# A change to a kernel

A Trainium2 kernel in raw Bass. Each change is traced through the code before it is run; then its result is given, and at the end why.

## The inputs

From the reference program:

~~~python
D_MODEL = 1024
BATCH = 1
SEQ = 512
DEPTH = 2
CHUNK = 64
Q_BLOCK = 128
D_FF = 2816
EPS = 1e-6
ROPE_BASE = 10000.0
ROPE_DIM = 32
MLA_HEADS = 8
MLA_Q_RANK = 256
MLA_KV_RANK = 128
MLA_NOPE = 64
MLA_ROPE = ROPE_DIM
MLA_V = 64
GLA_HEADS = 4
GLA_DK = 32
GLA_DV = 64
GLA_GATE_RANK = 16
GLA_TAU = 16.0
RET_HEADS = 4
RET_DK = ROPE_DIM
RET_DV = 64
MLA_WIDTH = MLA_HEADS * MLA_V
GLA_WIDTH = GLA_HEADS * GLA_DV
RET_WIDTH = RET_HEADS * RET_DV
MIX_WIDTH = MLA_WIDTH + GLA_WIDTH + RET_WIDTH
IN_SPLITS = (
    MLA_Q_RANK, MLA_KV_RANK, MLA_ROPE,
    GLA_HEADS * GLA_DK, GLA_HEADS * GLA_DK, GLA_WIDTH,
    GLA_GATE_RANK, GLA_WIDTH,
    RET_HEADS * RET_DK, RET_HEADS * RET_DK, RET_WIDTH,
    RET_WIDTH,
)
D_IN = sum(IN_SPLITS)
kernel_name = "hybrid_mla_gla_retention_macaron"
_drawn_inputs = setup_inputs
def setup_inputs(seed: int = 0) -> dict:
    key = jax.random.key(seed)
    ks = jax.random.split(key, 24)
    f32 = jnp.float32
    nrm = lambda k, shape, fan_in: jax.random.normal(k, shape, f32) * (fan_in ** -0.5)
    gain = lambda k, n: 1.0 + 0.02 * jax.random.normal(k, (DEPTH, n), f32)
    x = jax.random.normal(ks[0], (BATCH, SEQ, D_MODEL), f32)
    offset = jax.random.randint(ks[1], (BATCH, 1), 0, SEQ, dtype=jnp.int32)
    positions = offset + jnp.arange(SEQ, dtype=jnp.int32)[None, :]
    return {
        "x": x,
        "positions": positions,
        "ffn1_pre_g": gain(ks[2], D_MODEL),
        "ffn1_post_g": gain(ks[3], D_MODEL),
        "ffn1_w_gate": nrm(ks[4], (DEPTH, D_MODEL, D_FF), D_MODEL),
        "ffn1_w_up": nrm(ks[5], (DEPTH, D_MODEL, D_FF), D_MODEL),
        "ffn1_w_down": nrm(ks[6], (DEPTH, D_FF, D_MODEL), D_FF),
        "mix_pre_g": gain(ks[7], D_MODEL),
        "mix_post_g": gain(ks[8], D_MODEL),
        "w_in": nrm(ks[9], (DEPTH, D_MODEL, D_IN), D_MODEL),
        "mla_q_norm_g": gain(ks[10], MLA_Q_RANK),
        "mla_w_q_up": nrm(ks[11], (DEPTH, MLA_Q_RANK, MLA_HEADS * (MLA_NOPE + MLA_ROPE)), MLA_Q_RANK),
        "mla_kv_norm_g": gain(ks[12], MLA_KV_RANK),
        "mla_w_kv_up": nrm(ks[13], (DEPTH, MLA_KV_RANK, MLA_HEADS * (MLA_NOPE + MLA_V)), MLA_KV_RANK),
        "gla_w_gate_up": nrm(ks[14], (DEPTH, GLA_GATE_RANK, GLA_HEADS * GLA_DK), GLA_GATE_RANK),
        "gla_b_gate": 0.1 * jax.random.normal(ks[15], (DEPTH, GLA_HEADS * GLA_DK), f32),
        "gla_norm_g": gain(ks[16], GLA_DV),
        "ret_norm_g": gain(ks[17], RET_DV),
        "w_out": nrm(ks[18], (DEPTH, MIX_WIDTH, D_MODEL), MIX_WIDTH),
        "ffn2_pre_g": gain(ks[19], D_MODEL),
        "ffn2_post_g": gain(ks[20], D_MODEL),
        "ffn2_w_gate": nrm(ks[21], (DEPTH, D_MODEL, D_FF), D_MODEL),
        "ffn2_w_up": nrm(ks[22], (DEPTH, D_MODEL, D_FF), D_MODEL),
        "ffn2_w_down": nrm(ks[23], (DEPTH, D_FF, D_MODEL), D_FF),
    }
def setup_inputs(seed=0):
    import zlib
    import numpy as np
    out = dict(_drawn_inputs(seed))
    spreads = {}
    factors = {'mla_q_norm_g': 8.0,
     'mla_kv_norm_g': 7.035,
     'gla_norm_g': 14.664,
     'ret_norm_g': 15.744,
     'ffn2_pre_g': 3.818,
     'ffn2_post_g': 5.538}
    for name, (base, spread) in spreads.items():
        noise = np.random.default_rng([zlib.crc32(name.encode()), seed]).standard_normal(out[name].shape)
        drawn = base * np.exp(spread * noise) if base else spread * noise
        out[name] = __import__('jax').numpy.asarray(drawn.astype(out[name].dtype))
    for name, factor in factors.items():
        out[name] = (out[name] * factor).astype(out[name].dtype)
    return out
~~~

## The kernel

This version passes the check below. Parts that the changes do not touch are left out, as marked.

~~~python
from contextlib import ExitStack
import concourse.bass as bass
from concourse import mybir
ALU = mybir.AluOpType
ACT = mybir.ActivationFunctionType
F32 = mybir.dt.float32
F32R = mybir.dt.float32r
I32 = mybir.dt.int32
AX_X = mybir.AxisListType.X
P = 128
SEQ = 512
D = 1024
DT = D // P
DEPTH = 2
FF = 2816
FT = FF // P
CHUNK = 64
NCHUNK = SEQ // CHUNK
BLK = SEQ // P
EPS = 1e-6
TAU = 16.0
HEADS = 8
NOPE, ROPE, DV = 64, 32, 64
# ... lines 24 to 26 left out
GV = GH * DV
GATE_RANK = 16
MASKED = -3.0e38
FFN_PAIRS = FT + FT // 2
IN_PAIRS, OUT_PAIRS = 8, 4
# ... lines 32 to 37 stand in the diff
G_Q, G_KV, G_GLA, G_RET = 48, 50, 51, 52
GAINS = 53
C_ID = 0
# ... lines 41 to 44 left out
C_QDEC = C_LOW + CHUNK
C_KDEC = C_QDEC + CHUNK
C_CDEC = C_KDEC + CHUNK
# ... lines 48 to 54 stand in the diff
C2 = 0.0019350051879882812
C3 = TWO_PI - C1 - C2
ROUND = 12582912.0
DVE_STEPS = 158
ACT_STEPS = 2
def hybrid_trunk(nc, x_in, positions, stream, gains_in, w_q_up, w_kv_up, w_gate_up, b_gate, consts, out):
    ctx = ExitStack()
    with ctx:
        def sb(name, shape, dt=F32, stack=ctx):
            return stack.enter_context(nc.sbuf_tensor(name, shape, dt))
        per_layer, ahead = {}, {}
        def sem(name, times, before=0):
            made = ctx.enter_context(nc.semaphore(name))
            per_layer[made], ahead[made] = times, before
            return made
        def counter(layer):
            def due(semaphore, n):
                return layer * per_layer[semaphore] + n + ahead[semaphore]
            return due
        ps = ctx.enter_context(nc.psum_tensor("ps", [P, 8, 512], F32))
        x = sb("x", [P, DT, SEQ])
        xH = sb("xH", [P, DT, SEQ], F32R)
        xL = sb("xL", [P, DT, SEQ], F32R)
        raw = sb("raw", [P, 2, 2 * SLAB])
# ... lines 79 to 86 stand in the diff
        sq = sb("sq", [P, 2, SEQ])
        acc = sb("acc", [P, SEQ])
        ident = sb("ident", [P, P])
        ones = sb("ones", [P, 1])
        ones_row = sb("ones_row", [P, P])
        gains_all = sb("gains_all", [P, DEPTH, GAINS])
        gains = sb("gains", [P, GAINS])
        mean = sb("mean", [P, 32])
# ... lines 95 to 101 left out
        share = sb("share", [P, 2])
        with ExitStack() as hidden:
            hH = sb("hH", [P, FT, SEQ], F32R, hidden)
            hL = sb("hL", [P, FT, SEQ], F32R, hidden)
        mq = sb("mq", [P, 2, SEQ])
        ckv = sb("ckv", [P, SEQ])
        krgg = sb("krgg", [P, SEQ])
        gq = sb("gq", [P, SEQ])
        gk = sb("gk", [P, SEQ])
        rq = sb("rq", [P, SEQ])
# ... lines 112 to 118 stand in the diff
        wkv = sb("wkv", [P, HEADS * (NOPE + DV)])
        wgu = sb("wgu", [P, GH * DK])
        bias = sb("bias", [P, GH * DK])
        const = sb("const", [P, CONSTS])
        zg = sb("zg", [P, SEQ])
        eb = sb("eb", [P, SEQ])
        enb = sb("enb", [P, SEQ])
# ... lines 126 to 151 left out
        landed = [sem(f"pair_landed{i}", 16 * PAIRS // 2) for i in range(2)]
        wH_ready = sem("wH_ready", PAIRS)
# ... lines 154 to 173 stand in the diff
        hH_ready = sem("hH_ready", 2 * FT)
        hL_ready = sem("hL_ready", 2 * FT)
        dve_step = sem("dve_step", DVE_STEPS)
# ... lines 177 to 215 left out
        mixL_ready = sem("mixL_ready", 8)
# ... lines 217 to 230 left out
        turn_kept = sem("turn_kept", HEADS * BLK)
        head_done = sem("head_done", HEADS)
# ... lines 233 to 243 stand in the diff
                    sp.wait_ge(wL_ready, 2 * m + (slot - 1))
                    sp.dma_start(raw[:, slot, :], stream[2 * m + slot]).then_inc(landed[slot], 16)
            for n, k in enumerate(X_ORDER):
                sp.wait_ge(x_ready, ahead[x_ready] + DEPTH * per_layer[x_ready] - DT + n + 1)
                sp.dma_start(out[:, k, :], x[:, k, :]).then_inc(out_stored, 16)
            sp.wait_ge(out_stored, 16 * DT)
        @block.tensor
        def _(pe):
# ... lines 252 to 281 stand in the diff
                    for c in range(BLK):
                        last = mm(ps[:, bank, c * P:(c + 1) * P], rstd[:, c:c + 1].broadcast_to([P, P]), ident[:],
                                  start=True, stop=True)
                    last.then_inc(spread_ready, 1)
                def down_pair(p, slot, moving, first, last_pair):
                    pe.wait_ge(wH_ready, due(wH_ready, p + 1))
                    pe.wait_ge(wL_ready, due(wL_ready, p + 1))
                    for d in F_ORDER:
                        for j in range(2):
                            at = j * SLAB + d * P
                            h, l = moving[j]
                            last = three(ps[:, d, :], WH[:, slot, at:at + P], WL[:, slot, at:at + P], h, l,
                                         first and j == 0, last_pair and j == 1)
                        if last_pair and d != F_ORDER[-1]:
                            last.then_inc(f_ready, 1)
# ... lines 297 to 312 stand in the diff
                        pe.wait_ge(hL_ready, due(hL_ready, FT * f_stage + f + 2))
                        return [(hH[:, f + a, :], hL[:, f + a, :]) for a in range(2)]
                    for j in range(2):
                        down_pair(base + FT + j, (slot + j) % 2, hidden(j, 2 * j), j == 0, False)
                    with pe.Fori(1, FT // 4) as m:
                        for j in range(2):
                            down_pair(base + FT + 2 * m + j, (slot + j) % 2, hidden(j, 4 * m + 2 * j), False, False)
# ... lines 320 to 328 stand in the diff
                    def pair(i, banks, **kw):
                        tiles_pair(base + i, (slot + i) % 2, banks, **kw)
                    def values_pair(i, banks):
                        s = (slot + i) % 2
                        pe.wait_ge(wH_ready, due(wH_ready, base + i + 1))
                        pe.wait_ge(wL_ready, due(wL_ready, base + i + 1))
                        for b in range(BLK):
                            dst = ps[:, banks[b // 2], (b % 2) * GV:(b % 2 + 1) * GV]
                            for k in range(DT):
                                at, tok = k * GV, slice(b * P, (b + 1) * P)
                                mm(dst, xH[:, k, tok], WH[:, s, at:at + GV], start=k == 0, stop=False)
# ... lines 340 to 355 stand in the diff
                        last = mm(dst, ones_row[QK:QK + 1, :], bias[QK:QK + 1, :], start=False, stop=True)
                    last.then_inc(z_ready, 1)
                    values_pair(4, (2, 3))
                    pe.wait_ge(latent_sq, due(latent_sq, 3))
                    for c in range(BLK):
                        tok = slice(c * P, (c + 1) * P)
                        mm(ps[:, 6, c:c + 1], sq[:, 0, tok], ones[:], start=True, stop=False)
                        mm(ps[:, 6, c:c + 1], sq[:, 1, tok], ones[:], start=False, stop=True)
                        last = mm(ps[:, 6, 4 + c:5 + c], acc[:, tok], ones[:], start=True, stop=True)
                    last.then_inc(col_ready, 1)
# ... lines 366 to 374 left out
                    pe.wait_ge(rstd_ready, due(rstd_ready, norm + 2))
# ... lines 376 to 379 left out
                    last.then_inc(spread_ready, 1)
                    pair(7, (2, 3))
                    mm(ps[:, 5, :], rot, rq[:], start=True, stop=True).then_inc(rot_ready, 1)
                    pe.wait_ge(in_kept, due(in_kept, 10))
                    mm(ps[:, 0, :], rot, rk[:], start=True, stop=True).then_inc(rot_ready, 1)
                    mm(ps[0:QK, 1, :], rot[NOPE:QK, 0:QK], krgg[NOPE:QK, :], start=True, stop=True).then_inc(rot_ready, 1)
# ... lines 386 to 396 left out
                    for b in range(BLK):
                        banks = (4, 5) if b % 2 == 0 else (2, 3)
# ... lines 399 to 417 left out
                    def gr_values(b):
                        pe.wait_ge(gr_ready, due(gr_ready, b + 1))
                        for kind, (attn, state) in enumerate(((attn_g, s_gla), (attn_r, s_ret))):
                            for h in range(GH):
                                rows = slice(DV * (h % 2), DV * (h % 2 + 1))
                                bank = 2 * kind + h // 2
# ... lines 424 to 464 left out
                    def make_k(h):
# ... lines 466 to 469 left out
                        at = h * (NOPE + DV)
# ... lines 471 to 477 left out
                    for t in range(4):
                        for c in range(BLK):
                            for h in range(2):
                                at = t * 8 + 2 * c + h
# ... lines 482 to 534 left out
                    pe.wait_ge(mixL_ready, due(mixL_ready, 8))
# ... lines 536 to 544 left out
        def _(act):
            af = nc.scalar.activation
            steps = [0]
            with act.Fori(0, DEPTH) as layer:
                due = counter(layer)
                steps[0] = 0
                def link(instruction):
# ... lines 552 to 558 stand in the diff
                    af(WH[:, slot, :], raw[:, slot, :], ACT.Copy).then_inc(wH_ready, 1)
                def high_at(p):
                    high(p, p // 2, p % 2)
                def split_x(stage, p):
# ... lines 563 to 622 stand in the diff
                    act.dma_start(cos[:].bitcast(I32), positions.partition_broadcast(P)).then_inc(mix_landed, 16)
                    act.dma_start(wq[:, 0, :], w_q_up[layer, 0]).then_inc(mix_landed, 16)
                    act.dma_start(wq[:, 1, :], w_q_up[layer, 1]).then_inc(mix_landed, 16)
                    act.dma_start(wkv[:], w_kv_up[layer]).then_inc(mix_landed, 16)
                    high_at(base + 2)
                    high_at(base + 3)
                    act.wait_ge(angle_ready, due(angle_ready, 1))
                    af(cos[:], sin[:], ACT.Sin, scale=0.5).then_inc(sine_ready, 1)
                    act.wait_ge(sine_ready, due(sine_ready, 1))
                    af(sin[:], sin[:], ACT.Sin).then_inc(sine_ready, 1)
                    act.wait_ge(in_kept, due(in_kept, 3))
                    act.wait_ge(mean_ready, due(mean_ready, norm + 1))
                    for j in range(2):
                        af(sq[:, j, :], mq[:, j, :], ACT.Square).then_inc(latent_sq, 1)
                    af(acc[:], ckv[:], ACT.Square).then_inc(latent_sq, 1)
                    high_at(base + 4)
                    def keep_values(i):
                        banks = (2, 3) if i == 0 else (4, 5)
                        act.wait_ge(pair_done, due(pair_done, base + 5 + i))
                        for b in range(BLK):
                            last = af(v_tok[:, b, i * GV:(i + 1) * GV],
                                      ps[:, banks[b // 2], (b % 2) * GV:(b % 2 + 1) * GV], ACT.Copy,
                                      scale=rx_col[:, b:b + 1])
# ... lines 646 to 651 left out
                    af(kf[:], kf[:], ACT.Ln, bias=1.0).then_inc(soft_ready, 1)
# ... lines 653 to 655 left out
                    af(eb[:], ps[:, 7, :], ACT.Exp).then_inc(exp_ready, 1)
                    af(enb[:], ps[:, 7, :], ACT.Exp, scale=-1.0).then_inc(exp_ready, 1)
# ... lines 658 to 662 left out
                    for t in range(4):
                        act.wait_ge(in_kept, due(in_kept, 9 + t))
                        af(gates[t][:], gates[t][:], ACT.Silu).then_inc(gate_silu, 1)
# ... lines 666 to 668 left out
                    af(kt_gla[:].rearrange("p b f -> p (b f)"), ps[:, 6, :], ACT.Copy).then_inc(kt_kept, 1)
                    act.wait_ge(kt_psum, due(kt_psum, 2))
                    af(kt_ret[:].rearrange("p b f -> p (b f)"), ps[:, 7, :], ACT.Copy).then_inc(kt_kept, 1)
# ... lines 672 to 690 left out
                    def keep_q(h):
# ... lines 692 to 694 left out
                        af(qT[0:QK, h % 2, :], ps[0:QK, 0, :], ACT.Copy).then_inc(q_kept, 1)
                    def keep_k(h):
                        act.wait_ge(k_psum, due(k_psum, h + 1))
                        af(kT[0:NOPE, h % 2, :], ps[0:NOPE, 2, :], ACT.Copy).then_inc(k_kept, 1)
                    keep_q(0)
                    keep_k(0)
                    for t in range(4):
                        act.wait_ge(o_gated, due(o_gated, t + 1))
                        af(xH[:, 4 + t, :], o_tok[t][:], ACT.Copy).then_inc(mixH_ready, 1)
                    def exps(h, b):
                        n = h * BLK + b
                        width = (b + 1) * P
# ... lines 707 to 712 left out
                    def keep_turn(h, b):
# ... lines 714 to 717 left out
                        at = b * (b + 1) // 2 * P
                        af(probT[:, at:at + (b + 1) * P], ps[:, 5 + n % 2, 0:(b + 1) * P],
                           ACT.Copy).then_inc(turn_kept, 1)
                    for h in range(HEADS):
# ... lines 722 to 733 left out
                        if h % 2:
                            act.wait_ge(head_done, due(head_done, h + 1))
# ... lines 736 to 742 stand in the diff
        @block.vector
        def _(dve):
            tt, ts, stt = nc.vector.tensor_tensor, nc.vector.tensor_scalar, nc.vector.scalar_tensor_tensor
            steps = [0]
# ... lines 747 to 754 stand in the diff
                def link(instruction):
                    steps[0] += 1
                    instruction.then_inc(dve_step, 1)
                    dve.wait_ge(dve_step, due(dve_step, steps[0]))
                nc.vector.tensor_copy(gains[:], gains_all[:, bass.ds(layer, 1), :].rearrange("p a g -> p (a g)")).then_inc(gains_ready, 1)
                dve.wait_ge(gains_ready, due(gains_ready, 1))
                def lows(p, slot):
                    dve.wait_ge(wH_ready, due(wH_ready, p + 1))
# ... lines 763 to 779 stand in the diff
                    for j, dst in enumerate((gate, up)):
                        last = tt(dst[:], ps[:, banks[j], :], rstd_x[:], ALU.mult)
                    last.then_inc(gu_scaled, 1)
                    dve.wait_ge(silu_ready, due(silu_ready, n + 1))
# ... lines 784 to 846 stand in the diff
                    keep(1, mq[:, 1, :])
                    dve.wait_ge(pair_done, due(pair_done, base + 2))
                    keep(2, ckv)
                    keep(3, krgg, NOPE, QK + GATE_RANK)
                    dve.wait_ge(mix_landed, due(mix_landed, 16 * 7))
                    link(nc.vector.tensor_copy(sin[:], cos[:].bitcast(I32)))
                    link(ts(sin[:], sin[:], inv_freq, None, ALU.mult))
                    link(ts(cos[:], sin[:], 1.0 / TWO_PI, ROUND, ALU.mult, ALU.add))
                    link(ts(cos[:], cos[:], ROUND, None, ALU.subtract))
                    for c in (C1, C2, C3):
                        link(stt(sin[:], cos[:], -c, sin[:], ALU.mult, ALU.add))
                    ts(sin[:], sin[:], 3.1415925, -3.1415925, ALU.min, ALU.max).then_inc(angle_ready, 1)
                    dve.wait_ge(pair_done, due(pair_done, base + 3))
# ... lines 860 to 864 left out
                    ts(cos[:], cos[:], -2.0, 1.0, ALU.mult, ALU.add).then_inc(rope_ready, 1)
                    dve.wait_ge(pair_done, due(pair_done, base + 4))
# ... lines 867 to 869 left out
                    dve.wait_ge(col_ready, due(col_ready, norm + 2))
                    ts(mean[:, 0:BLK], ps[:, 6, 0:BLK], 1.0 / QR, EPS, ALU.mult, ALU.add)
                    ts(mean[:, BLK:2 * BLK], ps[:, 6, BLK:2 * BLK], 1.0 / KVR, EPS, ALU.mult, ALU.add).then_inc(mean_ready, 1)
                    dve.wait_ge(z_ready, due(z_ready, 1))
                    dve.wait_ge(soft_ready, due(soft_ready, 1))
                    stt(zg[:], ps[:, 7, :], 0.0, kf[:], ALU.min, ALU.subtract).then_inc(log_ready, 1)
# ... lines 876 to 879 left out
                    dve.wait_ge(spread_ready, due(spread_ready, norm + 2))
                    for j in range(2):
                        stt(mq[:, j, :], mq[:, j, :], gains[:, G_Q + j:G_Q + j + 1], ps[:, 6, :], ALU.mult,
                            ALU.mult).then_inc(latent_ready, 1)
                    stt(ckv[:], ckv[:], gains[:, G_KV:G_KV + 1], ps[:, 4, :], ALU.mult, ALU.mult).then_inc(latent_ready, 1)
                    dve.wait_ge(exp_ready, due(exp_ready, 3))
                    tt(kf[:], gk[:], enb[:], ALU.mult).then_inc(k_ready, 1)
                    tt(kb[:], gk[:], eb[:], ALU.mult).then_inc(k_ready, 1)
                    tt(zg[:], zg[:], gk[:], ALU.mult).then_inc(k_ready, 1)
# ... lines 889 to 920 left out
                    for b in range(BLK):
                        banks = (4, 5) if b % 2 == 0 else (2, 3)
                        dve.wait_ge(ds_ready, due(ds_ready, b + 1))
                        for c in range(2 if b < BLK - 1 else 1):
# ... lines 925 to 929 left out
                            else:
                                at = n * CHUNK + CHUNK - 1
# ... lines 932 to 966 left out
                    dve.wait_ge(spread_ready, due(spread_ready, norm + 3))
                    dve.wait_ge(gate_silu, due(gate_silu, 4))
                    dve.wait_ge(o_kept, due(o_kept, 4))
                    for t in range(4):
                        g = G_GLA if t < 2 else G_RET
                        link(stt(o_tok[t][:], o_tok[t][:], gains[:, g:g + 1], ps[:, 4 + t, :], ALU.mult, ALU.mult))
                        tt(o_tok[t][:], o_tok[t][:], gates[t][:], ALU.mult).then_inc(o_gated, 1)
                    for t in range(4):
                        dve.wait_ge(mixH_ready, due(mixH_ready, t + 1))
                        tt(xL[:, 4 + t, :], o_tok[t][:], xH[:, 4 + t, :].bitcast(F32), ALU.subtract).then_inc(mixL_ready, 1)
                    def tops(h, b):
                        n = h * BLK + b
                        width = (b + 1) * P
# ... lines 980 to 983 left out
                        ts(minus_top[:, n % 2:n % 2 + 1], top[:, n % 2:n % 2 + 1], -(QK ** -0.5), None,
                           ALU.mult).then_inc(top_ready, 1)
                    def probs(h, b):
# ... lines 987 to 990 left out
                        ts(pr, pr, share[:, n % 2:n % 2 + 1], None, ALU.mult).then_inc(prob_ready, 1)
                    for h in range(HEADS):
# ... lines 993 to 1002 left out
                        if h % 2:
                            dve.wait_ge(mixH_ready, due(mixH_ready, 4 + h // 2 + 1))
                            tt(xL[:, h // 2, :], ps[:, 7, :], xH[:, h // 2, :].bitcast(F32),
# ... lines 1006 to 1022 stand in the diff
                def power(norm, width):
                    pool.wait_ge(mean_ready, due(mean_ready, norm + 1))
                    nc.gpsimd.tensor_tensor(rstd[:, 0:width], mean[:, 0:width], minus_half[:, 0:width],
                                            ALU.pow).then_inc(rstd_ready, 1)
                split_x(0)
                power(0, 4)
# ... lines 1029 to 1035 stand in the diff
                pool.wait_ge(cleared, due(cleared, 1))
                power(3, 8)
                def queries(b):
# ... lines 1039 to 1054 left out
                pool.sem_inc(pool_passed)
                for j in range(2):
                    if j:
                        pool.wait_ge(kpe_copied, due(kpe_copied, 1))
                        pool.sem_inc(pool_passed)
                    nc.gpsimd.tensor_copy(kT[NOPE:QK, j, :], krgg[NOPE:QK, :]).then_inc(kpe_copied, 1)
                pool.wait_ge(kpe_copied, due(kpe_copied, 2))
                pool.sem_inc(pool_passed)
# ... lines 1063 to 1066 left out
def pack(np, inputs):
# ... lines 1068 to 1072 left out
    for l in range(DEPTH):
# ... lines 1074 to 1081 left out
        at = np.cumsum([0, 256, 128, 32, 128, 128, 256, 16, 256, 128, 128, 256, 256])
        mq, mkv, mkr, gq, gk, gv, gg, gr, rq, rk, rv, rg = (int(a) for a in at[:-1])
# ... lines 1084 to 1142 left out
~~~

## The check

Each version is built for the chip and then run in the instruction-level simulator with its race detector on. The run must end, and the outputs must be finite and agree with the reference within bounds. A version can fail by a data race, a semaphore race, a deadlock, NaN or inf, wrong values, a read of memory that it has not written, or a refusal by the build. The simulator fills memory that was never written with NaN and refuses most reads of bytes that still belong to an earlier tile.

## Change 1, to the kernel above

~~~diff
--- before.py
+++ after.py
@@ -32,6 +32,7 @@
 MIX_PAIRS = IN_PAIRS + OUT_PAIRS
 PAIRS = 2 * FFN_PAIRS + MIX_PAIRS
 SLAB = 8 * P
+SQUARES = 2 * DT - 1
 NORMS = 8
 G_PRE = (0, 16, 32)
 G_POST = (8, 24, 40)
@@ -48,7 +49,7 @@
 C_HSEL = C_CDEC + 1
 C_INV = C_HSEL + 2
 CONSTS = C_INV + 1
-X_ORDER = [1, 0, 2, 3, 4, 5, 6, 7]
+X_ORDER = [0, 1, 2, 3, 4, 5, 6, 7]
 F_ORDER = [4, 5, 6, 7, 0, 1, 2, 3]
 TWO_PI = 6.283185307179586
 C1 = 6.28125
@@ -79,8 +80,8 @@
         WH = sb("WH", [P, 2, 2 * SLAB], F32R)
         WL = sb("WL", [P, 2, 2 * SLAB], F32R)
         rstd_x = sb("rstd_x", [P, SEQ])
-        rstd_f = sb("rstd_f", [P, SEQ])
-        f0 = sb("f0", [P, SEQ])
+        f_last = sb("f_last", [P, SEQ])
+        gate3 = sb("gate3", [P, SEQ])
         gate = sb("gate", [P, SEQ])
         up = sb("up", [P, SEQ])
         xg = [gate, up]
@@ -112,7 +113,7 @@
         rk = sb("rk", [P, SEQ])
         o_tok = [gq, gk, rq, rk]
         v_tok = sb("v_tok", [P, BLK, 2 * GV])
-        gates = [gate, up, f0, rstd_f]
+        gates = [gate, up, f_last, gate3]
         cos = sb("cos", [P, SEQ])
         sin = sb("sin", [P, SEQ])
         wq = sb("wq", [P, 2, HEADS * QK])
@@ -154,20 +155,22 @@
         wL_ready = sem("wL_ready", PAIRS)
         pair_done = sem("pair_done", PAIRS, 2)
         start_landed = sem("start_landed", 0)
+        x_landed = [sem(f"x_landed{i}", 0) for i in range(4)]
         start_ready = sem("start_ready", 0)
         x_ready = sem("x_ready", 3 * DT, DT)
         gains_ready = sem("gains_ready", 1)
         xH_ready = sem("xH_ready", 3 * DT)
-        xL_ready = sem("xL_ready", 3 * DT)
+        xL0_ready = sem("xL0_ready", 3)
+        xL_ready = sem("xL_ready", 3 * (DT - 1))
         sq_ready = sem("sq_ready", 6 * DT)
-        sq_used = sem("sq_used", 6 * DT)
-        f0_ready = sem("f0_ready", 3)
+        sq_used = sem("sq_used", 3 * SQUARES)
+        f_last_kept = sem("f_last_kept", 3)
         f_ready = sem("f_ready", 3 * (DT - 1))
         col_ready = sem("col_ready", NORMS)
         mean_ready = sem("mean_ready", NORMS)
         rstd_ready = sem("rstd_ready", NORMS)
         spread_ready = sem("spread_ready", NORMS)
-        spread_kept = sem("spread_kept", 6)
+        spread_kept = sem("spread_kept", 3)
         gu_scaled = sem("gu_scaled", 2 * FT)
         silu_ready = sem("silu_ready", 2 * FT)
         h_ready = sem("h_ready", 2 * FT)
@@ -233,11 +236,15 @@
         block = ctx.enter_context(nc.Block())
         @block.sync
         def _(sp):
-            sp.dma_start(x[:], x_in).then_inc(start_landed, 16)
+            sp.dma_start(gains_all[:], gains_in.rearrange("l p g -> p l g")).then_inc(start_landed, 16)
+            sp.dma_start(raw[:, 0, :], stream[0]).then_inc(landed[0], 16)
+            for c in range(4):
+                sp.dma_start(x[:, 2 * c:2 * c + 2, :], x_in[:, 2 * c:2 * c + 2, :]).then_inc(x_landed[c], 16)
+            sp.dma_start(raw[:, 1, :], stream[1]).then_inc(landed[1], 16)
             sp.dma_start(ident[:], consts[:, C_ID:C_ID + P]).then_inc(start_landed, 16)
-            sp.dma_start(gains_all[:], gains_in.rearrange("l p g -> p l g")).then_inc(start_landed, 16)
-            for slot in range(2):
-                sp.dma_start(raw[:, slot, :], stream[slot]).then_inc(landed[slot], 16)
+            for c in range(4):
+                sp.wait_ge(x_landed[c], 16)
+                sp.sem_inc(x_ready, 2)
             with sp.Fori(1, DEPTH * PAIRS // 2) as m:
                 for slot in range(2):
                     sp.wait_ge(wH_ready, 2 * m + (slot - 1))
@@ -252,30 +259,47 @@
             mm = nc.tensor.matmul
             pe.sem_inc(pair_done, 2)
             pe.wait_ge(start_ready, 1)
-            pe.wait_ge(start_landed, 48)
+            pe.wait_ge(start_landed, 32)
             def three(dst, wh, wl, xh, xl, start, stop):
                 mm(dst, wh, xh, start=start, stop=False)
                 mm(dst, wh, xl, start=False, stop=False)
                 return mm(dst, wl, xh, start=False, stop=stop)
             with pe.Fori(0, DEPTH) as layer:
                 due = counter(layer)
-                def tiles_pair(p, slot, banks, widths=(P, P), split=None):
+                def first_pair(p, slot, banks, stage):
                     pe.wait_ge(wH_ready, due(wH_ready, p + 1))
                     pe.wait_ge(wL_ready, due(wL_ready, p + 1))
                     for n, k in enumerate(X_ORDER):
-                        if split is not None:
-                            pe.wait_ge(xH_ready, due(xH_ready, split + n + 1))
-                            pe.wait_ge(xL_ready, due(xL_ready, split + n + 1))
+                        pe.wait_ge(xH_ready, due(xH_ready, DT * stage + n + 1))
+                        for j in range(2):
+                            at = j * SLAB + k * P
+                            mm(ps[:, banks[j], :], WH[:, slot, at:at + P], xH[:, k, :], start=n == 0, stop=False)
+                            mm(ps[:, banks[j], :], WL[:, slot, at:at + P], xH[:, k, :], start=False, stop=False)
+                        if n == 0:
+                            pe.wait_ge(xL0_ready, due(xL0_ready, stage + 1))
+                        else:
+                            pe.wait_ge(xL_ready, due(xL_ready, (DT - 1) * stage + n))
+                        for j in range(2):
+                            at = j * SLAB + k * P
+                            last = mm(ps[:, banks[j], :], WH[:, slot, at:at + P], xL[:, k, :],
+                                      start=False, stop=n == DT - 1)
+                    last.then_inc(pair_done, 1)
+                def tiles_pair(p, slot, banks, widths=(P, P), spread_norm=None):
+                    pe.wait_ge(wH_ready, due(wH_ready, p + 1))
+                    pe.wait_ge(wL_ready, due(wL_ready, p + 1))
+                    for n, k in enumerate(X_ORDER):
+                        if n == DT // 2 and spread_norm is not None:
+                            spread(spread_norm, 7)
                         for j in range(2):
                             at = j * SLAB + k * P
                             last = three(ps[0:widths[j], banks[j], :], WH[:, slot, at:at + widths[j]],
                                          WL[:, slot, at:at + widths[j]], xH[:, k, :], xL[:, k, :],
                                          n == 0, n == DT - 1)
                     last.then_inc(pair_done, 1)
-                def columns(src, bank, squares):
+                def columns(bank, squares):
                     pe.wait_ge(sq_used, due(sq_used, squares))
                     for c in range(BLK):
-                        last = mm(ps[:, bank, c:c + 1], src[:, c * P:(c + 1) * P], ones[:], start=True, stop=True)
+                        last = mm(ps[:, bank, c:c + 1], acc[:, c * P:(c + 1) * P], ones[:], start=True, stop=True)
                     last.then_inc(col_ready, 1)
                 def spread(norm, bank):
                     pe.wait_ge(rstd_ready, due(rstd_ready, norm + 1))
@@ -297,16 +321,17 @@
                     last.then_inc(pair_done, 1)
                 def ffn(stage, f_stage, base, norm):
                     slot = base % 2
-                    for i in range(2):
-                        tiles_pair(base + i, (slot + i) % 2, (2 * i, 2 * i + 1),
-                                   split=DT * stage if i == 0 else None)
-                    columns(acc, 4, 2 * DT * stage + DT)
-                    spread(norm, 5)
-                    with pe.Fori(1, FT // 2) as i:
+                    first_pair(base, slot, (0, 1), stage)
+                    tiles_pair(base + 1, 1 - slot, (2, 3))
+                    columns(6, SQUARES * stage + DT)
+                    tiles_pair(base + 2, slot, (4, 5), spread_norm=norm)
+                    with pe.Fori(1, FT // 2 - 1) as i:
                         for j in range(2):
-                            pe.wait_ge(gu_scaled, due(gu_scaled, FT * f_stage + 2 * i + j - 1))
-                            tiles_pair(base + 2 * i + j, (slot + j) % 2, (2 * j, 2 * j + 1))
-                    pe.wait_ge(spread_kept, due(spread_kept, 2 * stage + 1))
+                            pe.wait_ge(gu_scaled, due(gu_scaled, FT * f_stage + 2 * i + j))
+                            tiles_pair(base + 2 * i + 1 + j, (slot + 1 + j) % 2, (2 * j, 2 * j + 1))
+                    pe.wait_ge(gu_scaled, due(gu_scaled, FT * (f_stage + 1) - 2))
+                    tiles_pair(base + FT - 1, 1 - slot, (0, 1))
+                    pe.wait_ge(spread_kept, due(spread_kept, stage + 1))
                     pe.wait_ge(gu_scaled, due(gu_scaled, FT * (f_stage + 1)))
                     def hidden(j, f):
                         pe.wait_ge(hH_ready, due(hH_ready, FT * f_stage + f + 2))
@@ -320,9 +345,17 @@
                     down_pair(base + FT + FT // 2 - 1, slot, hidden(0, FT - 2), False, True)
                     after(stage, norm + 1)
                 def after(stage, norm):
-                    pe.wait_ge(f0_ready, due(f0_ready, stage + 1))
-                    columns(acc, 0, 2 * DT * (stage + 1))
-                    spread(norm, 0)
+                    pe.wait_ge(f_last_kept, due(f_last_kept, stage + 1))
+                    pe.wait_ge(sq_used, due(sq_used, SQUARES * (stage + 1)))
+                    for c in range(BLK):
+                        mm(ps[:, 7, c:c + 1], acc[:, c * P:(c + 1) * P], ones[:], start=c == 0, stop=False,
+                           skip_group_check=True)
+                    pe.wait_ge(sq_ready, due(sq_ready, 2 * DT * (stage + 1)))
+                    for c in range(BLK):
+                        last = mm(ps[:, 7, c:c + 1], sq[:, 1, c * P:(c + 1) * P], ones[:], start=False, stop=True,
+                                  skip_group_check=True)
+                    last.then_inc(col_ready, 1)
+                    spread(norm, 7)
                 def mixer(base, norm):
                     stage = 1
                     slot = base % 2
@@ -340,16 +373,15 @@
                                 mm(dst, xH[:, k, tok], WL[:, s, at:at + GV], start=False, stop=False)
                                 last = mm(dst, xL[:, k, tok], WH[:, s, at:at + GV], start=False, stop=k == DT - 1)
                         last.then_inc(pair_done, 1)
-                    pair(0, (0, 1), split=DT * stage)
+                    first_pair(base, slot, (0, 1), stage)
                     pair(1, (2, 3), widths=(P, QK + GATE_RANK))
-                    columns(acc, 6, 2 * DT * stage + DT)
-                    spread(norm, 7)
-                    pair(2, (4, 5))
+                    columns(6, SQUARES * stage + DT)
+                    pair(2, (4, 5), spread_norm=norm)
                     pe.wait_ge(in_kept, due(in_kept, 2))
                     pair(3, (0, 1))
                     pe.wait_ge(in_kept, due(in_kept, 4))
                     pe.wait_ge(mix_landed, due(mix_landed, 16 * 7))
-                    pe.wait_ge(spread_kept, due(spread_kept, 3))
+                    pe.wait_ge(spread_kept, due(spread_kept, 2))
                     for b in range(BLK):
                         dst = ps[:, 7, b * P:(b + 1) * P]
                         mm(dst, krgg[QK:QK + GATE_RANK, b * P:(b + 1) * P], wgu[QK:QK + GATE_RANK, :], start=True, stop=False)
@@ -552,7 +584,6 @@
                     steps[0] += 1
                     instruction.then_inc(act_step, 1)
                     act.wait_ge(act_step, due(act_step, steps[0]))
-                act.wait_ge(gains_ready, due(gains_ready, 1))
                 def high(p, m, slot):
                     act.wait_ge(landed[slot], due(landed[slot], 16 * (m + 1)))
                     act.wait_ge(pair_done, due(pair_done, p - 1))
@@ -563,60 +594,64 @@
                     for n, k in enumerate(X_ORDER):
                         act.wait_ge(x_ready, due(x_ready, DT * stage + n + 1 - DT))
                         g = gains[:, G_PRE[stage] + k:G_PRE[stage] + k + 1]
-                        af(xH[:, k, :], x[:, k, :], ACT.Copy, scale=g)
-                        if n >= 2:
-                            act.wait_ge(xL_ready, due(xL_ready, DT * stage + n - 1))
-                        af(xg[n % 2][:], x[:, k, :], ACT.Copy, scale=g).then_inc(xH_ready, 1)
+                        last = af(xH[:, k, :], x[:, k, :], ACT.Copy, scale=g)
+                        if n:
+                            if n >= 3:
+                                act.wait_ge(xL_ready, due(xL_ready, (DT - 1) * stage + n - 2))
+                            last = af(xg[n % 2][:], x[:, k, :], ACT.Copy, scale=g)
+                        last.then_inc(xH_ready, 1)
                     high_at(p)
                     for n, k in enumerate(X_ORDER):
-                        square(2 * DT * stage + n, x[:, k, :])
-                def square(n, src):
+                        square(n, SQUARES * stage, x[:, k, :])
+                def square(n, used, src):
                     if n >= 2:
-                        act.wait_ge(sq_used, due(sq_used, n - 1))
+                        act.wait_ge(sq_used, due(sq_used, used + n - 1))
                     af(sq[:, n % 2, :], src, ACT.Square).then_inc(sq_ready, 1)
-                def keep_spread(norm, kept, dst, bank, scale):
+                def keep_spread(stage, norm):
                     act.wait_ge(spread_ready, due(spread_ready, norm + 1))
-                    af(dst[:], ps[:, bank, :], ACT.Copy, scale=scale).then_inc(spread_kept, 1)
+                    af(rstd_x[:], ps[:, 7, :], ACT.Copy).then_inc(spread_kept, 1)
                 def hidden(n, f):
                     act.wait_ge(gu_scaled, due(gu_scaled, n + 1))
                     af(gate[:], gate[:], ACT.Silu).then_inc(silu_ready, 1)
                     act.wait_ge(h_ready, due(h_ready, n + 1))
                     af(hH[:, f, :], up[:], ACT.Copy).then_inc(hH_ready, 1)
-                def after(stage, norm, scale, p):
+                def after(stage, p):
                     for n, d in enumerate(F_ORDER):
                         if n < DT - 1:
                             act.wait_ge(f_ready, due(f_ready, (DT - 1) * stage + n + 1))
                         else:
                             act.wait_ge(pair_done, due(pair_done, p + 1))
-                        square(2 * DT * stage + DT + n, ps[:, d, :])
-                    keep_spread(norm, 0, rstd_f, 0, scale)
+                        square(n, SQUARES * stage + DT, ps[:, d, :])
                 def ffn(stage, f_stage, base, norm):
+                    n0 = FT * f_stage
                     if stage == 0:
                         high_at(base)
+                        act.wait_ge(gains_ready, due(gains_ready, 1))
                     split_x(stage, base + 1)
-                    keep_spread(norm, 0, rstd_x, 5, 1.0)
                     high_at(base + 2)
-                    hidden(FT * f_stage, 0)
-                    slot = (base + 1) % 2
-                    with act.Fori(1, FT // 2) as i:
+                    high_at(base + 3)
+                    keep_spread(stage, norm)
+                    hidden(n0, 0)
+                    hidden(n0 + 1, 1)
+                    high_at(base + 4)
+                    hidden(n0 + 2, 2)
+                    with act.Fori(1, FT // 2 - 1) as i:
                         for j in range(2):
-                            f = 2 * i + j - 1
-                            p = base + 2 + f
-                            high(p, (base + 1 + j) // 2 + i, (base + 1 + j) % 2)
-                            hidden(FT * f_stage + f, f)
+                            f = 2 * i + 1 + j
+                            high(base + 2 + f, (base + 3 + j) // 2 + i, (base + 3 + j) % 2)
+                            hidden(n0 + f, f)
                     high_at(base + FT + 1)
-                    hidden(FT * (f_stage + 1) - 1, FT - 1)
+                    hidden(n0 + FT - 1, FT - 1)
                     with act.Fori(1, FT // 4) as m:
                         for j in range(2):
-                            p = base + FT + 2 * m + j
-                            high(p, (base + FT + j) // 2 + m, (base + FT + j) % 2)
+                            high(base + FT + 2 * m + j, (base + FT + j) // 2 + m, (base + FT + j) % 2)
                     high_at(base + FT + FT // 2 - 1)
                     if stage == 0:
                         high_at(base + FT + FT // 2)
-                    after(stage, norm + 1, 0.5, base + FFN_PAIRS - 1)
+                    after(stage, base + FFN_PAIRS - 1)
                 def mixer(base, norm):
                     split_x(1, base + 1)
-                    keep_spread(norm, 0, rstd_x, 7, 1.0)
+                    keep_spread(1, norm)
                     act.dma_start(const[:], consts).then_inc(mix_landed, 16)
                     act.dma_start(wgu[QK:QK + GATE_RANK, :], w_gate_up[layer]).then_inc(mix_landed, 16)
                     act.dma_start(bias[QK:QK + 1, :], b_gate[layer]).then_inc(mix_landed, 16)
@@ -736,7 +771,7 @@
                             af(xH[:, h // 2, :], ps[:, 7, :], ACT.Copy).then_inc(mixH_ready, 1)
                     for i in range(2, OUT_PAIRS + 1):
                         high_at(base + IN_PAIRS + i)
-                    after(1, norm + 3, 1.0, base + MIX_PAIRS - 1)
+                    after(1, base + MIX_PAIRS - 1)
                 ffn(0, 0, 0, 0)
                 mixer(FFN_PAIRS, 2)
                 ffn(2, 1, FFN_PAIRS + MIX_PAIRS, 6)
@@ -747,8 +782,7 @@
             nc.vector.memset(ones[:], 1.0)
             nc.vector.memset(ones_row[:], 1.0)
             nc.vector.memset(minus_half[:], -0.5).then_inc(start_ready, 1)
-            dve.wait_ge(start_landed, 48)
-            dve.sem_inc(x_ready, DT)
+            dve.wait_ge(start_landed, 32)
             with dve.Fori(0, DEPTH) as layer:
                 due = counter(layer)
                 steps[0] = 0
@@ -763,17 +797,21 @@
                     tt(WL[:, slot, :], raw[:, slot, :], WH[:, slot, :].bitcast(F32), ALU.subtract).then_inc(wL_ready, 1)
                 def low_at(p):
                     lows(p, p % 2)
-                def sum_squares(n0):
-                    for n in range(DT):
-                        dve.wait_ge(sq_ready, due(sq_ready, n0 + n + 1))
-                        if n:
-                            dve.wait_ge(sq_used, due(sq_used, n0 + n))
-                            tt(acc[:], acc[:], sq[:, (n0 + n) % 2, :], ALU.add).then_inc(sq_used, 1)
-                        else:
-                            nc.vector.tensor_copy(acc[:], sq[:, (n0 + n) % 2, :]).then_inc(sq_used, 1)
-                def mean_of(norm, bank, width):
+                def add_square(n, ready, used):
+                    dve.wait_ge(sq_ready, due(sq_ready, ready + n + 1))
+                    if n:
+                        dve.wait_ge(sq_used, due(sq_used, used + n))
+                        tt(acc[:], acc[:], sq[:, n % 2, :], ALU.add).then_inc(sq_used, 1)
+                    else:
+                        nc.vector.tensor_copy(acc[:], sq[:, 0, :]).then_inc(sq_used, 1)
+                def mean_of(norm, bank, scale, eps):
                     dve.wait_ge(col_ready, due(col_ready, norm + 1))
-                    ts(mean[:, 0:BLK], ps[:, bank, 0:BLK], 1.0 / width, EPS, ALU.mult, ALU.add).then_inc(mean_ready, 1)
+                    ts(mean[:, 0:BLK], ps[:, bank, 0:BLK], scale, eps, ALU.mult, ALU.add).then_inc(mean_ready, 1)
+                def low_first(stage):
+                    dve.wait_ge(xH_ready, due(xH_ready, DT * stage + 1))
+                    g = gains[:, G_PRE[stage]:G_PRE[stage] + 1]
+                    stt(xL[:, 0, :], x[:, 0, :], g, xH[:, 0, :].bitcast(F32), ALU.mult,
+                        ALU.subtract).then_inc(xL0_ready, 1)
                 def hidden(n, f, banks, first=False):
                     if not first:
                         dve.wait_ge(hL_ready, due(hL_ready, n))
@@ -784,63 +822,66 @@
                     tt(up[:], gate[:], up[:], ALU.mult).then_inc(h_ready, 1)
                     dve.wait_ge(hH_ready, due(hH_ready, n + 1))
                     tt(hL[:, f, :], up[:], hH[:, f, :].bitcast(F32), ALU.subtract).then_inc(hL_ready, 1)
-                def after(stage, norm, width):
-                    n0 = 2 * DT * stage + DT
-                    for n in range(DT):
-                        dve.wait_ge(sq_ready, due(sq_ready, n0 + n + 1))
-                        if n:
-                            dve.wait_ge(sq_used, due(sq_used, n0 + n))
-                            tt(acc[:], acc[:], sq[:, (n0 + n) % 2, :], ALU.add).then_inc(sq_used, 1)
-                        else:
-                            nc.vector.tensor_copy(acc[:], sq[:, (n0 + n) % 2, :]).then_inc(sq_used, 1)
-                        if F_ORDER[n] == 0:
-                            if stage == 1:
-                                dve.wait_ge(mixL_ready, due(mixL_ready, 8))
-                            nc.vector.tensor_copy(f0[:], ps[:, 0, :]).then_inc(f0_ready, 1)
-                    mean_of(norm, 0, D)
-                    dve.wait_ge(spread_kept, due(spread_kept, 2 * stage + 2))
+                def after(stage, norm, share):
+                    for n in range(DT - 1):
+                        add_square(n, 2 * DT * stage + DT, SQUARES * stage + DT)
+                        if F_ORDER[n] == 7:
+                            nc.vector.tensor_copy(f_last[:], ps[:, 7, :]).then_inc(f_last_kept, 1)
+                    mean_of(norm, 7, 1.0 / (D * share * share), EPS / (share * share))
+                    dve.wait_ge(spread_ready, due(spread_ready, norm + 1))
+                    link(nc.vector.tensor_copy(gate3[:], ps[:, 7, :]))
                     for n, k in enumerate(X_ORDER):
-                        src = f0[:] if k == 0 else ps[:, k, :]
-                        link(tt(acc[:], src, rstd_f[:], ALU.mult))
+                        src = f_last[:] if k == 7 else ps[:, k, :]
+                        link(tt(acc[:], src, gate3[:], ALU.mult))
                         g = G_POST[stage] + k
                         stt(x[:, k, :], acc[:], gains[:, g:g + 1], x[:, k, :], ALU.mult,
                             ALU.add).then_inc(x_ready, 1)
                         dve.wait_ge(x_ready, due(x_ready, DT * stage + n + 1))
+                        if n == 1 and stage < 2:
+                            low_first(stage + 1)
                 def ffn(stage, f_stage, base, norm):
                     n0 = FT * f_stage
                     if stage == 0:
                         low_at(base)
+                        low_first(0)
                     low_at(base + 1)
-                    sum_squares(2 * DT * stage)
-                    mean_of(norm, 4, D)
+                    for n in range(DT):
+                        add_square(n, 2 * DT * stage, SQUARES * stage)
                     low_at(base + 2)
-                    dve.wait_ge(spread_kept, due(spread_kept, 2 * stage + 1))
+                    mean_of(norm, 6, 1.0 / D, EPS)
+                    low_at(base + 3)
+                    dve.wait_ge(spread_kept, due(spread_kept, stage + 1))
                     hidden(n0, 0, (0, 1), first=True)
-                    with dve.Fori(1, FT // 2) as i:
+                    hidden(n0 + 1, 1, (2, 3))
+                    low_at(base + 4)
+                    dve.wait_ge(pair_done, due(pair_done, base + 3))
+                    hidden(n0 + 2, 2, (4, 5))
+                    with dve.Fori(1, FT // 2 - 1) as i:
                         for j in range(2):
-                            f = 2 * i + j - 1
-                            lows(base + 2 + f, (base + 1 + j) % 2)
+                            f = 2 * i + 1 + j
+                            lows(base + 2 + f, (base + 3 + j) % 2)
                             dve.wait_ge(pair_done, due(pair_done, base + f + 1))
-                            hidden(n0 + f, f, (2, 3) if j == 0 else (0, 1))
+                            hidden(n0 + f, f, (2 * j, 2 * j + 1))
                     low_at(base + FT + 1)
                     dve.wait_ge(pair_done, due(pair_done, base + FT))
-                    hidden(n0 + FT - 1, FT - 1, (2, 3))
+                    hidden(n0 + FT - 1, FT - 1, (0, 1))
                     with dve.Fori(1, FT // 4) as m:
                         for j in range(2):
                             lows(base + FT + 2 * m + j, (base + FT + j) % 2)
                     low_at(base + FT + FT // 2 - 1)
                     if stage == 0:
                         low_at(base + FT + FT // 2)
-                    after(stage, norm + 1, D)
+                    after(stage, norm + 1, 0.5)
                 def mixer(base, norm):
                     low_at(base + 1)
-                    sum_squares(2 * DT)
-                    mean_of(norm, 6, D)
+                    for n in range(DT):
+                        add_square(n, 2 * DT, SQUARES)
                     low_at(base + 2)
+                    mean_of(norm, 6, 1.0 / D, EPS)
                     low_at(base + 3)
                     def keep(bank, dst, r0=0, r1=P):
                         tt(dst[r0:r1], ps[r0:r1, bank, :], rstd_x[r0:r1, :], ALU.mult).then_inc(in_kept, 1)
-                    dve.wait_ge(spread_kept, due(spread_kept, 3))
+                    dve.wait_ge(spread_kept, due(spread_kept, 2))
                     nc.vector.tensor_copy(rx_col[:], rstd[:, 0:BLK])
                     dve.wait_ge(pair_done, due(pair_done, base + 1))
                     keep(0, mq[:, 0, :])
@@ -1006,17 +1047,18 @@
                                ALU.subtract).then_inc(mixL_ready, 1)
                     for i in range(OUT_PAIRS + 1):
                         low_at(base + IN_PAIRS + i)
-                    after(1, norm + 3, D)
+                    after(1, norm + 3, 1.0)
                 ffn(0, 0, 0, 0)
                 mixer(FFN_PAIRS, 2)
                 ffn(2, 1, FFN_PAIRS + MIX_PAIRS, 6)
+                print("STEPS", steps)
         @block.gpsimd
         def _(pool):
             pool.wait_ge(start_ready, 1)
             with pool.Fori(0, DEPTH) as layer:
                 due = counter(layer)
                 def split_x(stage):
-                    for n, k in enumerate(X_ORDER):
+                    for n, k in enumerate(X_ORDER[1:], 1):
                         pool.wait_ge(xH_ready, due(xH_ready, DT * stage + n + 1))
                         nc.gpsimd.tensor_tensor(xL[:, k, :], xg[n % 2][:], xH[:, k, :].bitcast(F32),
                                                 ALU.subtract).then_inc(xL_ready, 1)
@@ -1029,7 +1071,7 @@
                 power(1, 4)
                 split_x(1)
                 power(2, 4)
-                pool.wait_ge(spread_kept, due(spread_kept, 3))
+                pool.wait_ge(spread_kept, due(spread_kept, 2))
                 pool.sem_inc(pool_passed)
                 nc.gpsimd.memset(attn_g[:].rearrange("p h i -> p (h i)"), 0.0)
                 nc.gpsimd.memset(qx[:].rearrange("p a b h i -> p (a b h i)"), 0.0).then_inc(cleared, 1)
~~~

### Trace

1. The diff, in order.
- Constants: `SQUARES` = 15 is new; `X_ORDER` becomes 0..7 (it began 1, 0).
- Buffers: `rstd_f` and `f0` become `f_last` and `gate3`, also in `gates`.
- Semaphores: `x_landed[4]`, `xL0_ready` (3) and `f_last_kept` (3) are added; `xL_ready` becomes 21, `sq_used` 45, `spread_kept` 3. `DVE_STEPS` is untouched.
- SP: x loads in four pieces, and SP now increments `x_ready`.
- PE: new `first_pair`; `spread` inside `tiles_pair`; columns in banks 6 and 7; the first three FFN pairs use banks 0-5; new `after`.
- ACT: `split_x` makes no `xg` copy for tile 0; `keep_spread` is for `rstd_x` only; the FFN loop is shifted.
- DVE: `add_square`, `low_first`, a new `after` with one more `link`, the FFN shifted, a `print`.
- Pool: `split_x` starts at tile 1; one `spread_kept` target changes.

2. Start-up. `start_landed` now counts gains and ident only, so the target is 32, the full total. Each x piece has its own semaphore, which respects the Trainium skill's warning on DMAs that share one. SP adds 2 per piece: `x_ready` reaches 2, 4, 6, 8. ACT's first targets are n + 1 = 1..8, and tile k lies in piece k // 2, so each target covers its tile. DVE adds its own only after pairs that need all eight tiles. `landed[slot]` still receives 16 per slot. This closes.

3. Squares. For a stage the adds number 8 in `split_x` and 7 in `after`, 15 = `SQUARES`. Square n ≥ 2 waits for `used + n - 1`, the add that freed its slot. At n = 7 ACT waits for `used + 6` and writes `sq[:, 1]`; PE reads `sq[:, 1]` after `sq_ready` 16 * (stage + 1). No slot is overwritten early.

4. Column sums in bank 7. Is bank 7 still holding tile 7 of f? ACT squares it at n = 3 and DVE copies it to `f_last` after `add_square(3)`; PE waits for `f_last_kept`. The first matmul has `start=c == 0`, which clears the bits of the whole bank; columns 1..3 then find clear bits and overwrite, and the second round adds. That matches the PSUM rule in the Trainium skill. `gate3` is read from bank 7 after `spread_ready`. The sums come out right.

5. Scale. `1.0 / (D * share * share)` and `EPS / (share * share)` give, to the power -1/2, share times the rsqrt of the mean plus EPS. With share = 0.5 this is the former scale 0.5. Equal.

6. Tile 0's low part. `low_first(stage + 1)` waits for `xH_ready` 8 * (stage + 1) + 1, which ACT gives after `x_ready` for tile 0. DVE has already published that at n = 0, so no cycle arises. At n = 3 ACT rewrites `up` after `xL_ready` 7 * stage + 1, Pool's use of n = 1. Counts: 1 and 7 per stage, agreeing with 3 and 21.

7. PSUM reuse between `after` and the next `first_pair`. Question: are banks 0 and 1 free when `first_pair` begins? In DVE's `after(0, 1, 0.5)` the loop is `for n, k in enumerate(X_ORDER)` with `src = f_last[:] if k == 7 else ps[:, k, :]`.
- n = 0, k = 0: reads bank 0, links, the `stt` raises `x_ready` to its first value for stage 1.
- n = 1, k = 1: only now reads bank 1.
- n = 2: reads bank 2; n = 6 reads bank 6; n = 7 reads `f_last`.

ACT's `split_x(1, ...)` at n = 0 waits for that first increment, writes `xH[:, 0, :]` and raises `xH_ready` to 9 in layer 0. PE then passes `pe.wait_ge(xH_ready, due(xH_ready, DT * stage + n + 1))` for n = 0 and issues, for j = 0 and j = 1, matmuls into `ps[:, banks[j], :]` with `banks` = (0, 1). The j = 1 pair writes bank 1 with `start=True`.

8. Is anything else holding PE back from bank 1? The waits in front are `wH_ready` and `wL_ready` of the pair, both raised before `after`, and `xH_ready` 9, which follows tile 0 only. `xL0_ready` is waited for after the four matmuls, and `xH_ready` 10, which would follow DVE's read of bank 1, is waited for at the next n. PE's preceding `spread(norm, 7)` precedes DVE's loop. So DVE's `tt(acc[:], ps[:, 1, :], gate3[:], ALU.mult)` and the PE write to bank 1 are unordered. The old order 1, 0 made bank 1 the first read, and bank 0 was saved in `f0`; now bank 7 is the saved one. The Trainium skill says a TensorE write and a VectorE read on one bank and quadrant must be kept apart by a semaphore.

9. The other banks: `tiles_pair(base + 1, ..., (2, 3))` and the mixer's `pair(1, (2, 3))` follow all eight `xH_ready` waits of `first_pair`, hence the reads of banks 2..6. Only bank 1 is exposed. It recurs from mixer to second FFN and from layer 0 to layer 1.

10. DVE step counter. The old `after` linked 8 times per call; the new one links 9, by `link(nc.vector.tensor_copy(gate3[:], ps[:, 7, :]))`. Three calls per layer give 3 more than the passing 158, that is 161; no `link` is removed by the diff. `due` still adds `layer * 158`. In layer 1 the first link waits for 159 while the counter is already 161, so the wait passes before the `gate3` copy completes, and the next `tt` reads `gate3`. Later links each trail by three. The Trainium skill says that the DRAIN does not make a same-engine read after write safe. This is a second unordered access, in layer 1.

11. FFN rotation, briefly. Pairs 0, 1, 2 use banks 0-1, 2-3, 4-5; pair 2i + 1 + j uses 2j, 2j + 1 after `gu_scaled` 2i + j: for i = 1, pair 3 needs `gu_scaled` 2 (banks 0-1 are freed at 1), pair 4 needs 3. i = 9 ends at pair 20; pair 21 uses banks 0-1 after 20. DVE reads the same banks. ACT's trips cover f = 3..20. No fault.

12. Two faults of the same kind stand. The bank 1 overlap comes first, in layer 0 between first FFN and mixer, with no ordering on any schedule; the short `DVE_STEPS` follows in layer 1. Nothing points to a cycle or a build refusal before them. The forecast is a data race, a PE write to PSUM bank 1 against DVE's pending read.

Verdict before the run: it fails with a data race (chance of passing: 3 in 100).

### Result

The version failed with a data race.

~~~text
PsumBankConflict: PSUM bank conflict (core 0): PE WRITE(ps) and the earlier DVE READ(ps) both use PSUM bank 1, partitions 0-31, and nothing orders them: the earlier instruction is DVE instruction #149 and engine PE is only synchronized with DVE instructions through #148.
Prior Instruction I-4772 : DVE TensorTensor wait:S[x_ready]>=R[DVE_tmp_4769] out=[dt.float32@acc_set:[[512, 128], [1, 512]]] in=[dt.float32@ps_set+512:[[4096, 128], [1, 512]], dt.float32@gate3_set:[[512, 128], [1, 512]]] op=AluOpType.mult  update:S[dve_step]++1
Current Instruction I-906 :  PE Matmult out=[dt.float32@ps_set+512:[[4096, 128], [1, 512]]] in=[dt.float32r@xH_set:[[4096, 128], [1, 512]], dt.float32r@WH_set+3072:[[4096, 128], [1, 128]]] start_tensor_calc=True stop_tensor_calc=False tile_size=(128, 128) tile_position=(0, 0) 
~~~

## Trying a fix

Steps 7 and 8 found this: DVE #149 is the `gate3` multiply reading bank 1 (`ps_set+512`); PE's I-906, `first_pair`'s opening j = 1 matmul, knows DVE only through #148. Its first wait must cover two tiles. Step 10's count and the mixer's `keep_spread` order also need mending.

~~~diff
--- before.py
+++ after.py
@@ -57,5 +57,5 @@
 C3 = TWO_PI - C1 - C2
 ROUND = 12582912.0
-DVE_STEPS = 158
+DVE_STEPS = 161
 ACT_STEPS = 2
 def hybrid_trunk(nc, x_in, positions, stream, gains_in, w_q_up, w_kv_up, w_gate_up, b_gate, consts, out):
@@ -271,5 +271,5 @@
                     pe.wait_ge(wL_ready, due(wL_ready, p + 1))
                     for n, k in enumerate(X_ORDER):
-                        pe.wait_ge(xH_ready, due(xH_ready, DT * stage + n + 1))
+                        pe.wait_ge(xH_ready, due(xH_ready, DT * stage + max(n + 1, 2)))
                         for j in range(2):
                             at = j * SLAB + k * P
@@ -652,4 +652,5 @@
                 def mixer(base, norm):
                     split_x(1, base + 1)
+                    high_at(base + 2)
                     keep_spread(1, norm)
                     act.dma_start(const[:], consts).then_inc(mix_landed, 16)
@@ -660,5 +661,4 @@
                     act.dma_start(wq[:, 1, :], w_q_up[layer, 1]).then_inc(mix_landed, 16)
                     act.dma_start(wkv[:], w_kv_up[layer]).then_inc(mix_landed, 16)
-                    high_at(base + 2)
                     high_at(base + 3)
                     act.wait_ge(angle_ready, due(angle_ready, 1))
~~~

The second `xH_ready` follows DVE's bank 1 read through `x_ready`. 161 counts the three added links. The race hid a mixer deadlock: PE's spread sits in `pair(2)`, which needs `high_at(base + 2)`, yet ACT waited for that spread first; DVE's `low_at(base + 2)` stalled before the mean. The earlier call needs only pair `base` done, so no new cycle appears. The left-out lines and the squares' order remain the risk. Chance of passing: 82 in 100.

The patched version passed the check.

The run confirms the patch as a whole, in the simulator; it was not run on a chip. It cures the bank conflict. `max(n + 1, 2)` also holds back the bank 0 matmuls, and the first pair of each layer, which needed no such wait. The count and the moved `high_at(base + 2)` were not tested alone. The forecast's "needs only pair `base` done" is false: `high` also waits for `landed[slot]`. That wait closes no cycle, since SP loads this slab once `wH_ready` and `wL_ready` of pair `base` are raised.

## Why change 1 failed

The rule comes from the message and the PSUM page of the Trainium skill: two engines on one bank and quadrant need a semaphore between them. Before the change the first release of a tile already followed the only read still due on the first pair's two banks, since the other bank's tile had been copied out. A chip is exposed too: a collision raises an error and corrupts reads, and an early write destroys the tile.

The trace in hindsight. Steps 7 and 8 decided it: the pair, the bank and the mixer boundary all match the message.

Step 9 is false in "from layer 0 to layer 1". There PE's first pair waits for `wL_ready` of pair 0, which DVE raises by `low_at(base)` only after its linked reads in `after(2, ...)` are over, so bank 1 is protected. The recurrence from mixer to second FFN stands, because that pair's `low_at` precedes `after`; not run.

Step 10 recounts correctly: 9 links instead of 8, three calls, 158 + 3 = 161. The patched version sets `DVE_STEPS = 161`, so it lacks this second fault. The run of the failing version stopped at the bank conflict, so the fault's own failure is not run.

Step 12 is false in "Nothing points to a cycle". In the mixer, PE's `pair(2)` waits for `wH_ready` of `base + 2` before its spread, while ACT's `keep_spread(1, norm)` waits for that spread ahead of `high_at(base + 2)`. The FFN had its call moved ahead; the mixer did not. By the printed lines that is a deadlock behind the bank conflict and ahead of the layer 1 fault. It was not run by itself, and the patched version moves the call.

To carry over. When a change reorders the tiles whose completion releases the next stage, check that every PSUM bank which that stage's first matmuls write is read out, or saved elsewhere, before the release that those matmuls wait for. When it moves a wait into a later step, check on each engine that nothing which that step needs is queued behind the result.
